# A change to a kernel

A Trainium2 kernel in Tile. Each change is traced through the code before it is run; then its result is given, and at the end why.

## The inputs

From the reference program:

~~~python
D_MODEL = 1024
BATCH = 1
SEQ = 256
DEPTH = 2
N_A = DEPTH // 2
N_B = DEPTH - N_A
H_A = 16
NOPE_A = 64
ROPE_A = 32
V_A = 64
Q_LORA = 768
KV_LORA = 256
WIDTH_A = H_A * V_A
QBLOCK = 128
H_B = 16
HD_B = 64
WIDTH_B = H_B * HD_B
MOBA_BLOCK = 256
MOBA_TOPK = 3
QCHUNK = 8
THETA = 10000.0
LN_EPS = 1e-5
RMS_EPS = 1e-6
ALPHA = (2 * DEPTH) ** 0.25
BETA = (8 * DEPTH) ** (-0.25)
kernel_name = "yoco_mla_moba_gated_deepnorm"
_drawn_inputs = setup_inputs
def setup_inputs(seed: int = 0) -> dict:
    key = jax.random.key(seed)
    ks = jax.random.split(key, 14)
    def nrm(k, shape, fan_in, scale=1.0):
        return jax.random.normal(k, shape, jnp.float32) * (scale * fan_in ** -0.5)
    x = jax.random.normal(ks[0], (BATCH, SEQ, D_MODEL), jnp.float32)
    mla_w_in = nrm(ks[1], (N_A, D_MODEL, Q_LORA + KV_LORA + ROPE_A + WIDTH_A), D_MODEL)
    mla_q_norm = 1.0 + 0.02 * jax.random.normal(ks[2], (N_A, Q_LORA), jnp.float32)
    mla_kv_norm = 1.0 + 0.02 * jax.random.normal(ks[3], (N_A, KV_LORA), jnp.float32)
    mla_w_uq = nrm(ks[4], (N_A, Q_LORA, H_A * (NOPE_A + ROPE_A)), Q_LORA)
    mla_w_ukv = nrm(ks[5], (N_A, KV_LORA, H_A * (NOPE_A + V_A)), KV_LORA)
    mla_w_o = nrm(ks[6], (N_A, WIDTH_A, D_MODEL), WIDTH_A, BETA)
    moba_w_kv = nrm(ks[7], (D_MODEL, 2 * WIDTH_B), D_MODEL)
    moba_w_in = nrm(ks[8], (N_B, D_MODEL, 2 * WIDTH_B), D_MODEL)
    moba_w_o = nrm(ks[9], (N_B, WIDTH_B, D_MODEL), WIDTH_B, BETA)
    ln_g = 1.0 + 0.02 * jax.random.normal(ks[10], (DEPTH, D_MODEL), jnp.float32)
    ln_b = 0.02 * jax.random.normal(ks[11], (DEPTH, D_MODEL), jnp.float32)
    return {"x": x, "mla_w_in": mla_w_in, "mla_q_norm": mla_q_norm, "mla_kv_norm": mla_kv_norm,
            "mla_w_uq": mla_w_uq, "mla_w_ukv": mla_w_ukv, "mla_w_o": mla_w_o,
            "moba_w_kv": moba_w_kv, "moba_w_in": moba_w_in, "moba_w_o": moba_w_o,
            "ln_g": ln_g, "ln_b": ln_b}
def setup_inputs(seed=0):
    import zlib
    import numpy as np
    out = dict(_drawn_inputs(seed))
    spreads = {}
    factors = {'mla_q_norm': 8.0, 'mla_kv_norm': 8.0}
    for name, (base, spread) in spreads.items():
        noise = np.random.default_rng([zlib.crc32(name.encode()), seed]).standard_normal(out[name].shape)
        drawn = base * np.exp(spread * noise) if base else spread * noise
        out[name] = __import__('jax').numpy.asarray(drawn.astype(out[name].dtype))
    for name, factor in factors.items():
        out[name] = (out[name] * factor).astype(out[name].dtype)
    return out
~~~

## The kernel

This version passes the check below.

~~~python
import math
from contextlib import ExitStack
import numpy as np
import concourse.bass as bass
import concourse.tile as tile
from concourse import mybir
from concourse._compat import with_exitstack
F32 = mybir.dt.float32
F32R = mybir.dt.float32r
AF = mybir.ActivationFunctionType
ALU = mybir.AluOpType
P = 128
D = 1024
S = 256
H = 16
NP = 8
THETA = 10000.0
LN_EPS = 1e-5
RMS_EPS = 1e-6
ALPHA = (2 * 2) ** 0.25
SCALE_A = 96.0 ** -0.5
SCALE_B = 64.0 ** -0.5
NEG = -1.0e30
LOOK = 4
RAW_BUFS = 4
HL_BUFS = 8
@with_exitstack
def trunk(ctx, tc, xT, xtok, W, gq, gkv, lng, lnb, cosa, sina, coska, sinka, cosb, sinb, maskd, identd, out):
    nc = tc.nc
    PS = bass.MemoryType.PSUM
    cp = ctx.enter_context(tc.tile_pool(name="cp", bufs=1))
    wp = ctx.enter_context(tc.tile_pool(name="wp", bufs=1))
    tp = ctx.enter_context(tc.tile_pool(name="tp", bufs=2))
    pp = ctx.enter_context(tc.tile_pool(name="pp", bufs=2, space=PS))
    def f(ap):
        return ap.bitcast(F32)
    def bank(tag, bufs=2):
        return pp.tile([P, 512], F32, tag=tag, name=tag, bufs=bufs)
    def round_h(o, i, scale=None):
        if scale is None:
            nc.scalar.copy(o, i)
        else:
            nc.scalar.activation(o, i, AF.Identity, scale=scale)
    def rest_l(o, i, h):
        nc.vector.tensor_tensor(o, i, f(h), op=ALU.subtract)
    nunits = W.shape[0]
    width = [768 if 19 <= u < 23 else 1024 for u in range(nunits)]
    raws, hls = {}, {}
    state = {"raw": 0, "hl": 0}
    def load_raw(u):
        r = wp.tile([P, 1024], F32, tag="raw", name="raw", bufs=RAW_BUFS)
        nc.sync.dma_start(r[:, :width[u]], W[u, :, :width[u]])
        raws[u] = r
    def split_w(u):
        n = width[u]
        h = wp.tile([P, 1024], F32R, tag="wh", name="wh", bufs=HL_BUFS)
        l = wp.tile([P, 1024], F32R, tag="wl", name="wl", bufs=HL_BUFS)
        r = raws.pop(u)
        round_h(h[:, :n], r[:, :n])
        rest_l(l[:, :n], r[:, :n], h[:, :n])
        hls[u] = (h, l)
    def weights(u, look=LOOK):
        while state["hl"] < min(u + 1 + look, nunits):
            split_w(state["hl"])
            state["hl"] += 1
            while state["raw"] < min(state["hl"] + RAW_BUFS, nunits):
                load_raw(state["raw"])
                state["raw"] += 1
        return hls[u]
    xh = cp.tile([P, 8, S], F32R, tag="big_h", name="xh")
    xl = cp.tile([P, 8, S], F32R, tag="big_l", name="xl")
    xraw = []
    for c in range(4):
        if c < 2:
            t = wp.tile([P, 4, S], F32, tag="raw", name="xraw", bufs=RAW_BUFS)
            for d in range(2):
                nc.sync.dma_start(t[:, 2 * d:2 * d + 2, :], xT[:, 4 * c + 2 * d:4 * c + 2 * d + 2, :])
            xraw.append(t)
            load_raw(c)
    state["raw"] = 2
    def const(ap, shape, name, eng=None):
        t = cp.tile(shape, F32, name=name)
        (eng or nc.gpsimd).dma_start(t, ap)
        return t
    gqs = const(gq, [P, 6], "gqs")
    gkvs = const(gkv, [P, 2], "gkvs")
    kas = tp.tile([P, 2, S], F32, tag="z", name="kas", bufs=1)
    nc.gpsimd.dma_start(kas[64:128, 0, :], coska)
    nc.gpsimd.dma_start(kas[64:128, 1, :], sinka)
    coskas, sinkas = kas[:, 0, :], kas[:, 1, :]
    ident = const(identd, [P, P], "ident")
    masks = const(maskd, [P, 384], "masks")
    cosas = const(cosa, [P, S], "cosas")
    sinas = const(sina, [P, 2, S], "sinas")
    cosbs = const(cosb, [P, S], "cosbs")
    sinbs = const(sinb, [P, S], "sinbs")
    xts = cp.tile([P, 2, D], F32, tag="xres", name="xts", bufs=1)
    nc.gpsimd.dma_start(xts, xtok)
    ones = cp.tile([P, P], F32, name="ones")
    nc.vector.memset(ones, 1.0)
    eps_r = cp.tile([P, 1], F32, name="eps_r")
    nc.vector.memset(eps_r, RMS_EPS)
    mhalf = cp.tile([P, 1], F32, name="mhalf")
    nc.vector.memset(mhalf, -0.5)
    for c in range(4):
        xs = xraw[c // 2][:, 2 * (c % 2):2 * (c % 2) + 2, :]
        round_h(xh[:, 2 * c:2 * c + 2, :], xs)
        rest_l(xl[:, 2 * c:2 * c + 2, :], xs, xh[:, 2 * c:2 * c + 2, :])
    def passes(o, ah, al, bh, bl, start, stop, **kw):
        nc.tensor.matmul(o, ah, bh, start=start, stop=False, **kw)
        nc.tensor.matmul(o, ah, bl, start=False, stop=False, **kw)
        nc.tensor.matmul(o, al, bh, start=False, stop=stop, **kw)
    def chunk(o, w, c0, ah, al, ks):
        h, l = w
        n = len(ks)
        for i, k in enumerate(ks):
            cs = slice(c0 + i * P, c0 + (i + 1) * P)
            passes(o, h[:, cs], l[:, cs], ah[:, k, :], al[:, k, :], i == 0, i == n - 1)
    def token_product(banks, u0, nk, ah, al, tok, look=LOOK):
        for k in range(nk):
            h, l = weights(u0 + k, look)
            ts = slice(tok * P, (tok + 1) * P)
            for hf in range(2):
                cs = slice(hf * 512, hf * 512 + 512)
                passes(banks[hf], ah[:, k, ts], al[:, k, ts], h[:, cs], l[:, cs], k == 0, k == nk - 1)
    U_G1, U_KR, U_GA, U_UV, U_QR, U_KQ, U_OA, U_VB, U_B = 0, 8, 9, 17, 19, 23, 31, 39, 47
    g1 = [bank("s"), bank("s"), bank("pt"), bank("pt")]
    for k in range(8):
        h, l = weights(U_G1 + k)
        for c in range(8):
            o = g1[c // 2][:, (c % 2) * S:(c % 2) * S + S]
            cs = slice(c * P, (c + 1) * P)
            passes(o, h[:, cs], l[:, cs], xh[:, k, :], xl[:, k, :],
                   k == 0 and c % 2 == 0, k == 7, skip_group_check=True)
    kvsq = tp.tile([P, 512], F32, tag="t512", name="kvsq")
    nc.scalar.activation(kvsq, g1[0], AF.Square)
    kr_ps = bank("pv", 1)
    chunk(kr_ps[:, :S], weights(U_KR), 0, xh, xl, range(8))
    G = cp.tile([P, 8, S], F32, tag="G", name="G", bufs=1)
    def gate(u, j, n, Gt):
        ps = bank("gate", 1)
        for c in range(n):
            chunk(ps[:, c * S:(c + 1) * S], weights(u + c), 0, gate_h, gate_l, range(8))
        t = tp.tile([P, 512], F32, tag="t512", name="tanh")
        nc.scalar.activation(t[:, :n * S], ps[:, :n * S], AF.Tanh, scale=0.5)
        nc.vector.scalar_tensor_tensor(
            Gt[:, j:j + n, :], t[:, :n * S].rearrange("p (a b) -> p a b", b=S), 1.0,
            ps[:, :n * S].rearrange("p (a b) -> p a b", b=S), op0=ALU.add, op1=ALU.mult)
    gate_h, gate_l = xh, xl
    ss = bank("proj")
    for t in range(2):
        for c in range(2):
            nc.tensor.matmul(ss[:, t:t + 1], kvsq[:, c * S + t * P:c * S + (t + 1) * P], ones[:, 0:1], start=c == 0, stop=c == 1)
    rk = tp.tile([P, 2], F32, tag="rk", name="rk")
    nc.scalar.activation(rk, ss[:, 0:2], AF.Identity, scale=1.0 / 256, bias=eps_r)
    nc.gpsimd.tensor_tensor(rk, rk, mhalf.to_broadcast([P, 2]), op=ALU.pow)
    rbp = bank("proj")
    for t in range(2):
        nc.tensor.matmul(rbp[:, t * P:(t + 1) * P], rk[:, t:t + 1].to_broadcast([P, P]), ident, start=True, stop=True)
    rb = tp.tile([P, S], F32, tag="t256", name="rb")
    nc.scalar.copy(rb, rbp[:, :S])
    ch = cp.tile([P, 8, S], F32R, tag="act_h", name="ch", bufs=1)
    cl = cp.tile([P, 8, S], F32R, tag="act_l", name="cl", bufs=1)
    ckvh, ckvl, cqh, cql = ch[:, 0:2, :], cl[:, 0:2, :], ch[:, 2:8, :], cl[:, 2:8, :]
    for c in range(2):
        t = tp.tile([P, S], F32, tag="t256", name="ckv")
        nc.vector.scalar_tensor_tensor(t, g1[0][:, c * S:(c + 1) * S], gkvs[:, c:c + 1], rb, op0=ALU.mult, op1=ALU.mult)
        round_h(ckvh[:, c, :], t)
        rest_l(ckvl[:, c, :], t, ckvh[:, c, :])
    qsq = cp.tile([P, 6, S], F32, tag="V", name="qsq", bufs=1)
    for b in range(3):
        nc.scalar.activation(qsq[:, 2 * b:2 * b + 2, :], g1[1 + b].rearrange("p (a b) -> p a b", b=S), AF.Square)
        for c in range(2):
            src = g1[1 + b][:, c * S:(c + 1) * S]
            gc = gqs[:, 2 * b + c:2 * b + c + 1]
            round_h(cqh[:, 2 * b + c, :], src, gc)
            nc.vector.scalar_tensor_tensor(cql[:, 2 * b + c, :], src, gc, f(cqh[:, 2 * b + c, :]), op0=ALU.mult, op1=ALU.subtract)
    gate(U_GA, 0, 2, G)
    qs = bank("proj")
    for t in range(2):
        for c in range(6):
            nc.tensor.matmul(qs[:, t:t + 1], qsq[:, c, t * P:(t + 1) * P], ones[:, 0:1], start=c == 0, stop=c == 5)
    sca = cp.tile([P, 2], F32, name="sca")
    nc.scalar.activation(sca, qs[:, 0:2], AF.Identity, scale=1.0 / 768, bias=eps_r)
    nc.gpsimd.tensor_tensor(sca, sca, mhalf.to_broadcast([P, 2]), op=ALU.pow)
    nc.gpsimd.tensor_scalar(sca, sca, -SCALE_A, None, op0=ALU.mult)
    KQ = []
    for j in range(2):
        KQ.append((cp.tile([P, 2, 2, S], F32R, name="kqh%d" % j), cp.tile([P, 2, 2, S], F32R, name="kql%d" % j)))
    t1 = tp.tile([P, S], F32, tag="t256", name="kr1")
    t2 = tp.tile([P, S], F32, tag="t256", name="kr2")
    nc.vector.tensor_tensor(t1[64:96, :], kr_ps[64:96, :S], coskas[64:96, :], op=ALU.mult)
    nc.vector.tensor_tensor(t2[64:96, :], kr_ps[96:128, :S], sinkas[96:128, :], op=ALU.mult)
    nc.vector.tensor_tensor(t1[64:96, :], t1[64:96, :], t2[64:96, :], op=ALU.add)
    for j in range(2):
        for s in range(2):
            round_h(KQ[j][0][64:96, 0, s, :], t1[64:96, :])
            rest_l(KQ[j][1][64:96, 0, s, :], t1[64:96, :], KQ[j][0][64:96, 0, s, :])
    for j in range(1, 4):
        gate(U_GA + 2 * j, 2 * j, 2, G)
    V = cp.tile([P, 2, H, P], F32R, tag="V", name="V", bufs=1)
    def value_evac(Vt, banks, tok):
        for hf in range(2):
            src = banks[hf].rearrange("p (a b) -> p a b", b=64)
            hs = slice(8 * hf, 8 * hf + 8)
            round_h(Vt[:, tok, hs, 0:64], src)
            rest_l(Vt[:, tok, hs, 64:128], src, Vt[:, tok, hs, 0:64])
    for tok in range(2):
        banks = [bank("proj"), bank("proj")]
        token_product(banks, U_UV, 2, ckvh, ckvl, tok)
        value_evac(V, banks, tok)
    QR = []
    for g in range(2):
        ps = bank("proj")
        for ab in range(2):
            chunk(ps[:, ab * S:(ab + 1) * S], weights(U_QR + 2 * g + ab), 0, cqh, cql, range(6))
        p3 = ps.rearrange("p (a b) -> p a b", b=S)
        t1 = tp.tile([P, 2, S], F32, tag="t512", name="qr1")
        t2 = tp.tile([P, 2, S], F32, tag="t512b", name="qr2")
        nc.vector.tensor_tensor(t1, p3, cosas[:, None, :].to_broadcast([P, 2, S]), op=ALU.mult)
        nc.vector.tensor_tensor(t2, p3, sinas, op=ALU.mult)
        for ab in range(2):
            nc.gpsimd.tensor_tensor(t1[:, ab, :], t1[:, ab, :], t2[:, 1 - ab, :], op=ALU.add)
        qr = cp.tile([P, 2, 2, S], F32R, tag="m%d" % g, name="qr%d" % g, bufs=1)
        qh, ql = qr[:, 0], qr[:, 1]
        round_h(qh, t1)
        rest_l(ql, t1, qh)
        QR.append((qh, ql))
    def kq_mla(p):
        w = weights(U_KQ + p)
        ps = bank("proj")
        chunk(ps[:, :S], w, 0, ckvh, ckvl, range(2))
        chunk(ps[:, S:], w, 2 * P, cqh, cql, range(6))
        kh, kl = KQ[p % 2]
        p3 = ps.rearrange("p (a b) -> p a b", b=S)
        for s in range(2):
            src = p3[64 * s:64 * s + 64]
            round_h(kh[0:64, :, s, :], src)
            rest_l(kl[0:64, :, s, :], src, kh[0:64, :, s, :])
        g, pp4 = p // 4, p % 4
        for i in range(2):
            dst = KQ[p % 2][i]
            srcq = QR[g][i]
            for s in range(2):
                r0 = 32 * pp4 + 16 * s
                for ab in range(2):
                    nc.sync.dma_start(f(dst[64 + 16 * ab:80 + 16 * ab, 1, s, :]), f(srcq[r0:r0 + 16, ab, :]))
    def scores(heads, scale):
        Ps = []
        for (kh, kl, qh, ql) in heads:
            ps = bank("s")
            passes(ps[:, 0:S], qh[:, P:S], ql[:, P:S], kh, kl, True, True)
            passes(ps[:, S:S + P], qh[:, 0:P], ql[:, 0:P], kh[:, 0:P], kl[:, 0:P], True, True)
            e = tp.tile([P, 384], F32, tag="e", name="e", bufs=3)
            st = tp.tile([P, 6], F32, tag="st", name="st", bufs=4)
            for b, cs in ((0, slice(0, S)), (1, slice(S, S + P))):
                nc.vector.tensor_tensor_reduce(e[:, cs], ps[:, cs], masks[:, cs], scale=scale[b], scalar=3.0e38,
                                               op0=ALU.add, op1=ALU.min, accum_out=st[:, b:b + 1])
                nc.scalar.activation(e[:, cs], e[:, cs], AF.Exp, bias=st[:, b:b + 1], scale=-1.0, accum_out=st[:, 2 + b:3 + b])
            nc.vector.reciprocal(st[:, 4:6], st[:, 2:4])
            for b, cs in ((0, slice(0, S)), (1, slice(S, S + P))):
                nc.gpsimd.tensor_scalar(e[:, cs], e[:, cs], st[:, 4 + b:5 + b], 0.5, op0=ALU.mult, op1=ALU.mult)
            Ps.append(e)
        return Ps
    def transp(Ps):
        r = []
        for e in Ps:
            pt = bank("pt")
            for i, c0 in enumerate((S, 0, P)):
                nc.tensor.transpose(pt[:, i * P:(i + 1) * P], e[:, c0:c0 + P], ident)
            th = tp.tile([P, 384], F32R, tag="pth", name="pth", bufs=3)
            tl = tp.tile([P, 384], F32R, tag="ptl", name="ptl", bufs=3)
            round_h(th, pt[:, :384])
            rest_l(tl, pt[:, :384], th)
            r.append((th, tl))
        return r
    def values(p, pts, Vt, Gt, ogh, ogl):
        ps = bank("pv", 1)
        oa = tp.tile([P, S], F32, tag="oa", name="oa")
        ob = tp.tile([P, S], F32, tag="ob", name="ob")
        for s in range(2):
            th, tl = pts[s]
            c = s * S
            v0, v1 = Vt[:, 0, 2 * p + s, :], Vt[:, 1, 2 * p + s, :]
            nc.tensor.matmul(ps[:, c:c + S], v0, th[:, 0:S], start=True, stop=False, skip_group_check=True)
            nc.tensor.matmul(ps[:, c:c + S], v0, tl[:, 0:S], start=False, stop=False, skip_group_check=True)
            nc.tensor.matmul(ps[:, c + P:c + S], v1, th[:, S:S + P], start=False, stop=False, skip_group_check=True)
            nc.tensor.matmul(ps[:, c + P:c + S], v1, tl[:, S:S + P], start=False, stop=True, skip_group_check=True)
        for s in range(2):
            c = s * S
            rs = slice(64 * s, 64 * s + 64)
            nc.scalar.copy(ob[rs, :], ps[64:128, c:c + S])
            nc.vector.tensor_tensor(oa[rs, :], ps[0:64, c:c + S], ob[rs, :], op=ALU.add)
        nc.gpsimd.tensor_tensor(oa, oa, Gt[:, p, :], op=ALU.mult)
        round_h(ogh[:, p, :], oa)
        rest_l(ogl[:, p, :], oa, ogh[:, p, :])
    ogh = cp.tile([P, 8, S], F32R, tag="big_h", name="ogh")
    ogl = cp.tile([P, 8, S], F32R, tag="big_l", name="ogl")
    def heads_mla(p):
        kh, kl = KQ[p % 2]
        return [(kh[0:96, 0, s, :], kl[0:96, 0, s, :], kh[0:96, 1, s, :], kl[0:96, 1, s, :]) for s in range(2)]
    kq_mla(0)
    kq_mla(1)
    sc_a = [sca[:, 1:2], sca[:, 0:1]]
    prev = None
    for i in range(8):
        Ps = scores(heads_mla(i), sc_a)
        if i + 2 < 8:
            kq_mla(i + 2)
        if prev is not None:
            values(i - 1, prev, V, G, ogh, ogl)
        prev = transp(Ps)
    weights(U_OA + 2)
    values(7, prev, V, G, ogh, ogl)
    def load_ln(layer):
        gb = cp.tile([P, D], F32, tag="m0", name="lng", bufs=1)
        bb = cp.tile([P, D], F32, tag="m1", name="lnb", bufs=1)
        nc.sync.dma_start(gb, lng[layer:layer + 1, :].to_broadcast([P, D]))
        nc.sync.dma_start(bb, lnb[layer:layer + 1, :].to_broadcast([P, D]))
        return gb, bb
    def layer_norm(banks, res, dst, gb, bb):
        z = tp.tile([P, D], F32, tag="z", name="z", bufs=1)
        st = tp.tile([P, 2, 6], F32, tag="bst", name="bst")
        mv = tp.tile([P, 4], F32, tag="mv", name="mv")
        for hf in range(2):
            cs = slice(hf * 512, hf * 512 + 512)
            nc.vector.scalar_tensor_tensor(z[:, cs], res[:, cs], ALPHA, banks[hf], op0=ALU.mult, op1=ALU.add)
            nc.vector.bn_stats(st[:, hf, :], z[:, cs])
        nc.vector.bn_aggr(mv[:, 0:2], st)
        nc.gpsimd.tensor_scalar(mv[:, 2:3], mv[:, 1:2], LN_EPS, None, op0=ALU.add)
        nc.gpsimd.tensor_tensor(mv[:, 3:4], mv[:, 2:3], mhalf, op=ALU.pow)
        for hf in range(2):
            cs = slice(hf * 512, hf * 512 + 512)
            nc.vector.scalar_tensor_tensor(z[:, cs], z[:, cs], mv[:, 0:1], gb[:, cs], op0=ALU.subtract, op1=ALU.mult)
            nc.vector.scalar_tensor_tensor(dst[:, cs], z[:, cs], mv[:, 3:4], bb[:, cs], op0=ALU.mult, op1=ALU.add)
    x1 = xts
    x1h = cp.tile([P, 8, S], F32R, tag="act_h", name="x1h", bufs=1)
    x1l = cp.tile([P, 8, S], F32R, tag="act_l", name="x1l", bufs=1)
    gb, bb = load_ln(0)
    def x1_transposes(tok):
        for q in range(2):
            pt = bank("pt")
            for i in range(4):
                c = 4 * q + i
                nc.tensor.transpose(pt[:, i * P:(i + 1) * P], x1[:, tok, c * P:(c + 1) * P], ident)
            src = pt.rearrange("p (a b) -> p a b", b=P)
            hd = x1h[:, 4 * q:4 * q + 4, tok * P:(tok + 1) * P]
            round_h(hd, src)
            rest_l(x1l[:, 4 * q:4 * q + 4, tok * P:(tok + 1) * P], src, hd)
    b0 = [bank("proj"), bank("proj")]
    token_product(b0, U_OA, 8, ogh, ogl, 0, 2)
    b1 = [bank("s"), bank("s")]
    token_product(b1, U_OA, 8, ogh, ogl, 1)
    layer_norm(b0, xts[:, 0, :], x1[:, 0, :], gb, bb)
    x1_transposes(0)
    VB = cp.tile([P, 2, H, P], F32R, tag="V", name="VB", bufs=1)
    b0 = [bank("proj"), bank("proj")]
    token_product(b0, U_VB, 8, x1h, x1l, 0, 0)
    layer_norm(b1, xts[:, 1, :], x1[:, 1, :], gb, bb)
    x1_transposes(1)
    value_evac(VB, b0, 0)
    b1 = [bank("proj"), bank("proj")]
    token_product(b1, U_VB, 8, x1h, x1l, 1)
    value_evac(VB, b1, 1)
    gb, bb = load_ln(1)
    cos2 = cosbs[:, None, :].to_broadcast([P, 2, S])
    sin2 = sinbs[:, None, :].to_broadcast([P, 2, S])
    U_KB, U_QB, U_GB, u = [0] * 8, [0] * 8, [0] * 8, U_B
    for p in range(2):
        U_KB[p], U_QB[p] = u, u + 1
        u += 2
    for i in range(8):
        if i + 2 < 8:
            U_KB[i + 2], U_QB[i + 2] = u, u + 1
            u += 2
        U_GB[i] = u
        u += 1
    U_OB = u
    def kq_moba(p):
        ps = bank("proj")
        chunk(ps[:, :S], weights(U_KB[p]), 0, x1h, x1l, range(8))
        chunk(ps[:, S:], weights(U_QB[p]), 0, x1h, x1l, range(8))
        p3 = ps.rearrange("p (a b) -> p a b", b=S)
        t1 = tp.tile([P, 2, S], F32, tag="t512", name="r1")
        rot = tp.tile([P, 2, S], F32, tag="t512b", name="rot")
        nc.vector.tensor_tensor(t1, p3, cos2, op=ALU.mult)
        for a in range(4):
            s = a ^ 1
            nc.scalar.copy(rot[32 * a:32 * a + 32], p3[32 * s:32 * s + 32])
        nc.gpsimd.tensor_tensor(rot, rot, sin2, op=ALU.mult)
        nc.gpsimd.tensor_tensor(t1, t1, rot, op=ALU.add)
        kh, kl = (t[:, :, 0, :] for t in KQ[p % 2])
        round_h(kh, t1)
        rest_l(kl, t1, kh)
        return kh, kl
    def heads_moba(kq):
        kh, kl = kq
        return [tuple(t[64 * s:64 * s + 64, j, :] for j in (0, 1) for t in (kh, kl)) for s in range(2)]
    gate_h, gate_l = x1h, x1l
    G2 = cp.tile([P, 8, S], F32, tag="G", name="G2", bufs=1)
    ogh2 = cp.tile([P, 8, S], F32R, tag="big_h", name="ogh2")
    ogl2 = cp.tile([P, 8, S], F32R, tag="big_l", name="ogl2")
    kqs = {0: kq_moba(0), 1: kq_moba(1)}
    sc_b = [-SCALE_B, -SCALE_B]
    prev = None
    for i in range(8):
        Ps = scores(heads_moba(kqs.pop(i)), sc_b)
        if i + 2 < 8:
            kqs[i + 2] = kq_moba(i + 2)
        gate(U_GB[i], i, 1, G2)
        if prev is not None:
            values(i - 1, prev, VB, G2, ogh2, ogl2)
        prev = transp(Ps)
    weights(U_OB + 2)
    values(7, prev, VB, G2, ogh2, ogl2)
    b0 = [bank("proj"), bank("proj")]
    token_product(b0, U_OB, 8, ogh2, ogl2, 0, 2)
    b1 = [bank("s"), bank("s")]
    token_product(b1, U_OB, 8, ogh2, ogl2, 1)
    for tok, bk in ((0, b0), (1, b1)):
        layer_norm(bk, x1[:, tok, :], x1[:, tok, :], gb, bb)
        nc.sync.dma_start(out[tok], x1[:, tok, :])
def _tables(dim):
    inv = (np.float32(THETA) ** (-np.arange(0, dim, 2, dtype=np.float32) / np.float32(dim))).astype(np.float32)
    ang = np.arange(S, dtype=np.float32)[:, None] * inv[None, :]
    return np.cos(ang).astype(np.float32).T, np.sin(ang).astype(np.float32).T
def _units(a):
    w_in = a["mla_w_in"][0]
    uq = a["mla_w_uq"][0].reshape(768, H, 96)
    ukv = a["mla_w_ukv"][0].reshape(256, H, 128)
    wkv, win = a["moba_w_kv"], a["moba_w_in"][0]
    def feat(w):
        k = w.shape[0] // P
        return w.reshape(k, P, w.shape[1]).transpose(1, 0, 2).reshape(P, -1)
    units = []
    g1 = np.concatenate([w_in[:, 768:1024], w_in[:, :768]], axis=1)
    units += [g1[k * P:(k + 1) * P] for k in range(8)]
    kr = w_in[:, 1024:1056]
    kr = np.concatenate([kr, kr[:, 16:], kr[:, :16]], axis=1)
    units.append(feat(np.concatenate([kr, kr], axis=1)))
    gate = w_in[:, 1056:]
    units += [feat(gate[:, c * P:(c + 1) * P]) for c in range(8)]
    uv = ukv[:, :, 64:].reshape(256, 1024)
    units += [uv[k * P:(k + 1) * P] for k in range(2)]
    for g in range(2):
        for ab in range(2):
            r = uq[:, 8 * g:8 * g + 8, 64 + 16 * ab:80 + 16 * ab].reshape(768, P)
            r = feat(r)
            units.append(np.concatenate([r, r[:, :256]], axis=1))
    for p in range(8):
        k = ukv[:, 2 * p:2 * p + 2, :64].reshape(256, P)
        q = uq[:, 2 * p:2 * p + 2, :64].reshape(768, P)
        units.append(np.concatenate([feat(k), feat(q)], axis=1))
    wo = a["mla_w_o"][0]
    units += [wo[k * P:(k + 1) * P] for k in range(8)]
    wv = wkv[:, 1024:]
    units += [wv[k * P:(k + 1) * P] for k in range(8)]
    def kq(p):
        return [feat(wkv[:, p * P:(p + 1) * P]), feat(win[:, p * P:(p + 1) * P])]
    units += kq(0) + kq(1)
    for i in range(8):
        if i + 2 < 8:
            units += kq(i + 2)
        units.append(feat(win[:, 1024 + i * P:1024 + (i + 1) * P]))
    wo = a["moba_w_o"][0]
    units += [wo[k * P:(k + 1) * P] for k in range(8)]
    return np.ascontiguousarray(np.stack(units))
def kernel(**inputs):
    import concourse.bacc as bacc
    from concourse.bass_utils import run_bass_kernel_spmd
    a = {k: np.asarray(v) for k, v in inputs.items()}
    x = a["x"][0]
    ca, sa = _tables(32)
    cb, sb = _tables(64)
    tri = np.where(np.arange(P)[None, :] <= np.arange(P)[:, None], 0.0, NEG).astype(np.float32)
    arrays = {
        "xT": x.T.reshape(8, P, S).transpose(1, 0, 2),
        "xtok": x.reshape(2, P, D).transpose(1, 0, 2),
        "W": _units(a),
        "gq": a["mla_q_norm"][0].reshape(6, P).T,
        "gkv": a["mla_kv_norm"][0].reshape(2, P).T,
        "lng": a["ln_g"],
        "lnb": a["ln_b"],
        "cosa": np.tile(ca, (8, 1)),
        "sina": np.stack([np.tile(sa, (8, 1)), -np.tile(sa, (8, 1))], axis=1),
        "coska": np.concatenate([ca, ca, ca, ca], axis=0),
        "sinka": np.concatenate([-sa, sa, -sa, sa], axis=0),
        "cosb": np.tile(cb, (4, 1)),
        "sinb": np.concatenate([-sb, sb, -sb, sb], axis=0),
        "mask": np.concatenate([np.zeros((P, P), np.float32), tri, tri], axis=1),
        "ident": np.eye(P, dtype=np.float32),
    }
    arrays = {k: np.ascontiguousarray(v, dtype=np.float32) for k, v in arrays.items()}
    nc = bacc.Bacc("TRN2", target_bir_lowering=False, num_devices=1)
    args = [nc.dram_tensor("in_" + k, v.shape, F32, kind="ExternalInput").ap() for k, v in arrays.items()]
    args.append(nc.dram_tensor("out_0", (2, P, D), F32, kind="ExternalOutput").ap())
    with tile.TileContext(nc, schedule_with_timeline_sim=True) as tc:
        trunk(tc, *args)
    r = run_bass_kernel_spmd(nc, [{"in_" + k: v for k, v in arrays.items()}], core_ids=[0])
    return r.results[0]["out_0"].reshape(1, S, D)
~~~

## The check

Each version is built for the chip and then run in the instruction-level simulator with its race detector on. The run must end, and the outputs must be finite and agree with the reference within bounds. A version can fail by a data race, a semaphore race, a deadlock, NaN or inf, wrong values, a read of memory that it has not written, or a refusal by the build. The simulator fills memory that was never written with NaN and refuses most reads of bytes that still belong to an earlier tile. Tile gives a tile its slot at its first write; tiles of one tag take their slots in the order in which the code first writes them, while other ready work may be reordered; a deadlock over slots is found when the kernel is built.

## Change 1, to the kernel above

~~~diff
--- before.py
+++ after.py
@@ -21,9 +21,32 @@
 SCALE_A = 96.0 ** -0.5
 SCALE_B = 64.0 ** -0.5
 NEG = -1.0e30
+GATES_FIRST = 2
+def _order():
+    o = [("g1", k) for k in range(8)] + [("kr", 0)]
+    o += [("ga", c) for c in range(GATES_FIRST)]
+    o += [("qr", c) for c in range(4)] + [("kq", 0), ("kq", 1), ("uv", 0), ("uv", 1)]
+    g = GATES_FIRST
+    for i in range(8):
+        if i + 2 < 8:
+            o.append(("kq", i + 2))
+        if g < 8:
+            o.append(("ga", g))
+            g += 1
+    o += [("oa", k) for k in range(8)] + [("vb", k) for k in range(8)]
+    o += [("kb", 0), ("qb", 0), ("kb", 1), ("qb", 1)]
+    for i in range(8):
+        if i + 2 < 8:
+            o += [("kb", i + 2), ("qb", i + 2)]
+        o.append(("gb", i))
+    o += [("ob", k) for k in range(8)]
+    return o
+ORDER = _order()
 LOOK = 4
 RAW_BUFS = 4
-HL_BUFS = 8
+HL_BUFS = 7
+G_BUFS = 5
+LAG = 5
 @with_exitstack
 def trunk(ctx, tc, xT, xtok, W, gq, gkv, lng, lnb, cosa, sina, coska, sinka, cosb, sinb, maskd, identd, out):
     nc = tc.nc
@@ -44,7 +67,7 @@
     def rest_l(o, i, h):
         nc.vector.tensor_tensor(o, i, f(h), op=ALU.subtract)
     nunits = W.shape[0]
-    width = [768 if 19 <= u < 23 else 1024 for u in range(nunits)]
+    width = [768 if n == "qr" else 1024 for n, _ in ORDER]
     raws, hls = {}, {}
     state = {"raw": 0, "hl": 0}
     def load_raw(u):
@@ -67,8 +90,8 @@
                 load_raw(state["raw"])
                 state["raw"] += 1
         return hls[u]
-    xh = cp.tile([P, 8, S], F32R, tag="big_h", name="xh")
-    xl = cp.tile([P, 8, S], F32R, tag="big_l", name="xl")
+    xh = cp.tile([P, 8, S], F32R, tag="x_h", name="xh")
+    xl = cp.tile([P, 8, S], F32R, tag="x_l", name="xl")
     xraw = []
     for c in range(4):
         if c < 2:
@@ -84,19 +107,17 @@
         return t
     gqs = const(gq, [P, 6], "gqs")
     gkvs = const(gkv, [P, 2], "gkvs")
-    kas = tp.tile([P, 2, S], F32, tag="z", name="kas", bufs=1)
+    kas = tp.tile([P, 2, S], F32, tag="t512", name="kas")
     nc.gpsimd.dma_start(kas[64:128, 0, :], coska)
     nc.gpsimd.dma_start(kas[64:128, 1, :], sinka)
     coskas, sinkas = kas[:, 0, :], kas[:, 1, :]
     ident = const(identd, [P, P], "ident")
-    masks = const(maskd, [P, 384], "masks")
+    masks = const(maskd, [P, S], "masks")
     cosas = const(cosa, [P, S], "cosas")
-    sinas = const(sina, [P, 2, S], "sinas")
+    sinas = const(sina, [P, S], "sinas")
     cosbs = const(cosb, [P, S], "cosbs")
     sinbs = const(sinb, [P, S], "sinbs")
-    xts = cp.tile([P, 2, D], F32, tag="xres", name="xts", bufs=1)
-    nc.gpsimd.dma_start(xts, xtok)
-    ones = cp.tile([P, P], F32, name="ones")
+    ones = cp.tile([P, 1], F32, name="ones")
     nc.vector.memset(ones, 1.0)
     eps_r = cp.tile([P, 1], F32, name="eps_r")
     nc.vector.memset(eps_r, RMS_EPS)
@@ -116,17 +137,29 @@
         for i, k in enumerate(ks):
             cs = slice(c0 + i * P, c0 + (i + 1) * P)
             passes(o, h[:, cs], l[:, cs], ah[:, k, :], al[:, k, :], i == 0, i == n - 1)
-    def token_product(banks, u0, nk, ah, al, tok, look=LOOK):
-        for k in range(nk):
-            h, l = weights(u0 + k, look)
-            ts = slice(tok * P, (tok + 1) * P)
-            for hf in range(2):
-                cs = slice(hf * 512, hf * 512 + 512)
-                passes(banks[hf], ah[:, k, ts], al[:, k, ts], h[:, cs], l[:, cs], k == 0, k == nk - 1)
-    U_G1, U_KR, U_GA, U_UV, U_QR, U_KQ, U_OA, U_VB, U_B = 0, 8, 9, 17, 19, 23, 31, 39, 47
+    def token_product(banks, name, nk, ah, al, tok, k, look):
+        h, l = weights(U[name, k], look)
+        ts = slice(tok * P, (tok + 1) * P)
+        for hf in range(2):
+            cs = slice(hf * 512, hf * 512 + 512)
+            passes(banks[hf], ah[:, k, ts], al[:, k, ts], h[:, cs], l[:, cs], k == 0, k == nk - 1)
+    def token_products(name, nk, ah, al, tags, lag, done):
+        banks = [None, None]
+        for i in range(nk + lag):
+            for tok in range(2):
+                k = i - lag * tok
+                if 0 <= k < nk:
+                    if k == 0:
+                        banks[tok] = [bank(tags[tok]), bank(tags[tok])]
+                    token_product(banks[tok], name, nk, ah, al, tok, k, max(0, HL_BUFS - 2 - lag) if nk > 2 else LOOK)
+                    if k == nk - 1:
+                        done(tok, banks[tok])
+    U = {}
+    for n, (name, idx) in enumerate(ORDER):
+        U[name, idx] = n
     g1 = [bank("s"), bank("s"), bank("pt"), bank("pt")]
     for k in range(8):
-        h, l = weights(U_G1 + k)
+        h, l = weights(U["g1", k])
         for c in range(8):
             o = g1[c // 2][:, (c % 2) * S:(c % 2) * S + S]
             cs = slice(c * P, (c + 1) * P)
@@ -135,17 +168,16 @@
     kvsq = tp.tile([P, 512], F32, tag="t512", name="kvsq")
     nc.scalar.activation(kvsq, g1[0], AF.Square)
     kr_ps = bank("pv", 1)
-    chunk(kr_ps[:, :S], weights(U_KR), 0, xh, xl, range(8))
-    G = cp.tile([P, 8, S], F32, tag="G", name="G", bufs=1)
-    def gate(u, j, n, Gt):
+    chunk(kr_ps[:, :S], weights(U["kr", 0]), 0, xh, xl, range(8))
+    Gs = {}
+    def gate(name, j):
         ps = bank("gate", 1)
-        for c in range(n):
-            chunk(ps[:, c * S:(c + 1) * S], weights(u + c), 0, gate_h, gate_l, range(8))
-        t = tp.tile([P, 512], F32, tag="t512", name="tanh")
-        nc.scalar.activation(t[:, :n * S], ps[:, :n * S], AF.Tanh, scale=0.5)
-        nc.vector.scalar_tensor_tensor(
-            Gt[:, j:j + n, :], t[:, :n * S].rearrange("p (a b) -> p a b", b=S), 1.0,
-            ps[:, :n * S].rearrange("p (a b) -> p a b", b=S), op0=ALU.add, op1=ALU.mult)
+        chunk(ps[:, :S], weights(U[name, j]), 0, gate_h, gate_l, range(8))
+        t = tp.tile([P, S], F32, tag="t256", name="tanh")
+        nc.scalar.activation(t, ps[:, :S], AF.Tanh, scale=0.5)
+        g = tp.tile([P, S], F32, tag="G", name="G", bufs=G_BUFS)
+        nc.vector.scalar_tensor_tensor(g, t, 1.0, ps[:, :S], op0=ALU.add, op1=ALU.mult)
+        Gs[j] = g
     gate_h, gate_l = xh, xl
     ss = bank("proj")
     for t in range(2):
@@ -175,7 +207,8 @@
             gc = gqs[:, 2 * b + c:2 * b + c + 1]
             round_h(cqh[:, 2 * b + c, :], src, gc)
             nc.vector.scalar_tensor_tensor(cql[:, 2 * b + c, :], src, gc, f(cqh[:, 2 * b + c, :]), op0=ALU.mult, op1=ALU.subtract)
-    gate(U_GA, 0, 2, G)
+    for j in range(GATES_FIRST):
+        gate("ga", j)
     qs = bank("proj")
     for t in range(2):
         for c in range(6):
@@ -186,7 +219,8 @@
     nc.gpsimd.tensor_scalar(sca, sca, -SCALE_A, None, op0=ALU.mult)
     KQ = []
     for j in range(2):
-        KQ.append((cp.tile([P, 2, 2, S], F32R, name="kqh%d" % j), cp.tile([P, 2, 2, S], F32R, name="kql%d" % j)))
+        t = cp.tile([P, 2, 2, 2, S], F32R, name="kq%d" % j)
+        KQ.append((t[:, :, :, 0, :], t[:, :, :, 1, :], t))
     t1 = tp.tile([P, S], F32, tag="t256", name="kr1")
     t2 = tp.tile([P, S], F32, tag="t256", name="kr2")
     nc.vector.tensor_tensor(t1[64:96, :], kr_ps[64:96, :S], coskas[64:96, :], op=ALU.mult)
@@ -196,55 +230,39 @@
         for s in range(2):
             round_h(KQ[j][0][64:96, 0, s, :], t1[64:96, :])
             rest_l(KQ[j][1][64:96, 0, s, :], t1[64:96, :], KQ[j][0][64:96, 0, s, :])
-    for j in range(1, 4):
-        gate(U_GA + 2 * j, 2 * j, 2, G)
-    V = cp.tile([P, 2, H, P], F32R, tag="V", name="V", bufs=1)
-    def value_evac(Vt, banks, tok):
-        for hf in range(2):
-            src = banks[hf].rearrange("p (a b) -> p a b", b=64)
-            hs = slice(8 * hf, 8 * hf + 8)
-            round_h(Vt[:, tok, hs, 0:64], src)
-            rest_l(Vt[:, tok, hs, 64:128], src, Vt[:, tok, hs, 0:64])
-    for tok in range(2):
-        banks = [bank("proj"), bank("proj")]
-        token_product(banks, U_UV, 2, ckvh, ckvl, tok)
-        value_evac(V, banks, tok)
     QR = []
     for g in range(2):
         ps = bank("proj")
         for ab in range(2):
-            chunk(ps[:, ab * S:(ab + 1) * S], weights(U_QR + 2 * g + ab), 0, cqh, cql, range(6))
+            chunk(ps[:, ab * S:(ab + 1) * S], weights(U["qr", 2 * g + ab]), 0, cqh, cql, range(6))
         p3 = ps.rearrange("p (a b) -> p a b", b=S)
         t1 = tp.tile([P, 2, S], F32, tag="t512", name="qr1")
         t2 = tp.tile([P, 2, S], F32, tag="t512b", name="qr2")
         nc.vector.tensor_tensor(t1, p3, cosas[:, None, :].to_broadcast([P, 2, S]), op=ALU.mult)
-        nc.vector.tensor_tensor(t2, p3, sinas, op=ALU.mult)
+        nc.vector.tensor_tensor(t2, p3, sinas[:, None, :].to_broadcast([P, 2, S]), op=ALU.mult)
         for ab in range(2):
-            nc.gpsimd.tensor_tensor(t1[:, ab, :], t1[:, ab, :], t2[:, 1 - ab, :], op=ALU.add)
+            nc.gpsimd.tensor_tensor(t1[:, ab, :], t1[:, ab, :], t2[:, 1 - ab, :], op=ALU.add if ab else ALU.subtract)
         qr = cp.tile([P, 2, 2, S], F32R, tag="m%d" % g, name="qr%d" % g, bufs=1)
-        qh, ql = qr[:, 0], qr[:, 1]
+        qh, ql = qr[:, :, 0, :], qr[:, :, 1, :]
         round_h(qh, t1)
         rest_l(ql, t1, qh)
-        QR.append((qh, ql))
+        QR.append(qr)
     def kq_mla(p):
-        w = weights(U_KQ + p)
+        w = weights(U["kq", p])
         ps = bank("proj")
         chunk(ps[:, :S], w, 0, ckvh, ckvl, range(2))
         chunk(ps[:, S:], w, 2 * P, cqh, cql, range(6))
-        kh, kl = KQ[p % 2]
+        kh, kl, _ = KQ[p % 2]
         p3 = ps.rearrange("p (a b) -> p a b", b=S)
         for s in range(2):
             src = p3[64 * s:64 * s + 64]
             round_h(kh[0:64, :, s, :], src)
             rest_l(kl[0:64, :, s, :], src, kh[0:64, :, s, :])
         g, pp4 = p // 4, p % 4
-        for i in range(2):
-            dst = KQ[p % 2][i]
-            srcq = QR[g][i]
-            for s in range(2):
-                r0 = 32 * pp4 + 16 * s
-                for ab in range(2):
-                    nc.sync.dma_start(f(dst[64 + 16 * ab:80 + 16 * ab, 1, s, :]), f(srcq[r0:r0 + 16, ab, :]))
+        for ab in range(2):
+            dst = KQ[p % 2][2][64 + 16 * ab:80 + 16 * ab, 1].rearrange("i s h t -> i s (h t)")
+            src = QR[g][32 * pp4:32 * pp4 + 32, ab].rearrange("(s i) h t -> i s (h t)", i=16)
+            nc.sync.dma_start(f(dst), f(src))
     def scores(heads, scale):
         Ps = []
         for (kh, kl, qh, ql) in heads:
@@ -254,7 +272,7 @@
             e = tp.tile([P, 384], F32, tag="e", name="e", bufs=3)
             st = tp.tile([P, 6], F32, tag="st", name="st", bufs=4)
             for b, cs in ((0, slice(0, S)), (1, slice(S, S + P))):
-                nc.vector.tensor_tensor_reduce(e[:, cs], ps[:, cs], masks[:, cs], scale=scale[b], scalar=3.0e38,
+                nc.vector.tensor_tensor_reduce(e[:, cs], ps[:, cs], masks[:, S - (cs.stop - cs.start):], scale=scale[b], scalar=3.0e38,
                                                op0=ALU.add, op1=ALU.min, accum_out=st[:, b:b + 1])
                 nc.scalar.activation(e[:, cs], e[:, cs], AF.Exp, bias=st[:, b:b + 1], scale=-1.0, accum_out=st[:, 2 + b:3 + b])
             nc.vector.reciprocal(st[:, 4:6], st[:, 2:4])
@@ -274,7 +292,7 @@
             rest_l(tl, pt[:, :384], th)
             r.append((th, tl))
         return r
-    def values(p, pts, Vt, Gt, ogh, ogl):
+    def values(p, pts, Vt, ogh, ogl):
         ps = bank("pv", 1)
         oa = tp.tile([P, S], F32, tag="oa", name="oa")
         ob = tp.tile([P, S], F32, tag="ob", name="ob")
@@ -291,35 +309,45 @@
             rs = slice(64 * s, 64 * s + 64)
             nc.scalar.copy(ob[rs, :], ps[64:128, c:c + S])
             nc.vector.tensor_tensor(oa[rs, :], ps[0:64, c:c + S], ob[rs, :], op=ALU.add)
-        nc.gpsimd.tensor_tensor(oa, oa, Gt[:, p, :], op=ALU.mult)
+        nc.gpsimd.tensor_tensor(oa, oa, Gs.pop(p), op=ALU.mult)
         round_h(ogh[:, p, :], oa)
         rest_l(ogl[:, p, :], oa, ogh[:, p, :])
     ogh = cp.tile([P, 8, S], F32R, tag="big_h", name="ogh")
     ogl = cp.tile([P, 8, S], F32R, tag="big_l", name="ogl")
     def heads_mla(p):
-        kh, kl = KQ[p % 2]
+        kh, kl, _ = KQ[p % 2]
         return [(kh[0:96, 0, s, :], kl[0:96, 0, s, :], kh[0:96, 1, s, :], kl[0:96, 1, s, :]) for s in range(2)]
     kq_mla(0)
     kq_mla(1)
+    V = cp.tile([P, 2, H, P], F32R, tag="V", name="V", bufs=1)
+    def value_evac(Vt, banks, tok):
+        for hf in range(2):
+            src = banks[hf].rearrange("p (a b) -> p a b", b=64)
+            hs = slice(8 * hf, 8 * hf + 8)
+            round_h(Vt[:, tok, hs, 0:64], src)
+            rest_l(Vt[:, tok, hs, 64:128], src, Vt[:, tok, hs, 0:64])
+    token_products("uv", 2, ckvh, ckvl, ("proj", "proj"), 2, lambda tok, bk: value_evac(V, bk, tok))
     sc_a = [sca[:, 1:2], sca[:, 0:1]]
     prev = None
     for i in range(8):
         Ps = scores(heads_mla(i), sc_a)
         if i + 2 < 8:
             kq_mla(i + 2)
+        if i + GATES_FIRST < 8:
+            gate("ga", i + GATES_FIRST)
         if prev is not None:
-            values(i - 1, prev, V, G, ogh, ogl)
+            values(i - 1, prev, V, ogh, ogl)
         prev = transp(Ps)
-    weights(U_OA + 2)
-    values(7, prev, V, G, ogh, ogl)
+    weights(U["oa", 2])
+    values(7, prev, V, ogh, ogl)
     def load_ln(layer):
-        gb = cp.tile([P, D], F32, tag="m0", name="lng", bufs=1)
-        bb = cp.tile([P, D], F32, tag="m1", name="lnb", bufs=1)
+        gb = cp.tile([P, D], F32, tag="lng", name="lng", bufs=1)
+        bb = cp.tile([P, D], F32, tag="lnb", name="lnb", bufs=1)
         nc.sync.dma_start(gb, lng[layer:layer + 1, :].to_broadcast([P, D]))
         nc.sync.dma_start(bb, lnb[layer:layer + 1, :].to_broadcast([P, D]))
         return gb, bb
     def layer_norm(banks, res, dst, gb, bb):
-        z = tp.tile([P, D], F32, tag="z", name="z", bufs=1)
+        z = dst
         st = tp.tile([P, 2, 6], F32, tag="bst", name="bst")
         mv = tp.tile([P, 4], F32, tag="mv", name="mv")
         for hf in range(2):
@@ -333,53 +361,38 @@
             cs = slice(hf * 512, hf * 512 + 512)
             nc.vector.scalar_tensor_tensor(z[:, cs], z[:, cs], mv[:, 0:1], gb[:, cs], op0=ALU.subtract, op1=ALU.mult)
             nc.vector.scalar_tensor_tensor(dst[:, cs], z[:, cs], mv[:, 3:4], bb[:, cs], op0=ALU.mult, op1=ALU.add)
-    x1 = xts
     x1h = cp.tile([P, 8, S], F32R, tag="act_h", name="x1h", bufs=1)
     x1l = cp.tile([P, 8, S], F32R, tag="act_l", name="x1l", bufs=1)
     gb, bb = load_ln(0)
+    x1 = [cp.tile([P, D], F32, tag="m%d" % t, name="x1_%d" % t, bufs=1) for t in range(2)]
+    xts = []
+    for t in range(2):
+        xt = wp.tile([P, D], F32, tag="raw", name="xt", bufs=RAW_BUFS)
+        nc.sync.dma_start(xt, xtok[:, t, :])
+        xts.append(xt)
     def x1_transposes(tok):
         for q in range(2):
             pt = bank("pt")
             for i in range(4):
                 c = 4 * q + i
-                nc.tensor.transpose(pt[:, i * P:(i + 1) * P], x1[:, tok, c * P:(c + 1) * P], ident)
+                nc.tensor.transpose(pt[:, i * P:(i + 1) * P], x1[tok][:, c * P:(c + 1) * P], ident)
             src = pt.rearrange("p (a b) -> p a b", b=P)
             hd = x1h[:, 4 * q:4 * q + 4, tok * P:(tok + 1) * P]
             round_h(hd, src)
             rest_l(x1l[:, 4 * q:4 * q + 4, tok * P:(tok + 1) * P], src, hd)
-    b0 = [bank("proj"), bank("proj")]
-    token_product(b0, U_OA, 8, ogh, ogl, 0, 2)
-    b1 = [bank("s"), bank("s")]
-    token_product(b1, U_OA, 8, ogh, ogl, 1)
-    layer_norm(b0, xts[:, 0, :], x1[:, 0, :], gb, bb)
-    x1_transposes(0)
+    def finish_a(tok, bk):
+        layer_norm(bk, xts[tok], x1[tok], gb, bb)
+        x1_transposes(tok)
+    token_products("oa", 8, ogh, ogl, ("proj", "s"), LAG, finish_a)
     VB = cp.tile([P, 2, H, P], F32R, tag="V", name="VB", bufs=1)
-    b0 = [bank("proj"), bank("proj")]
-    token_product(b0, U_VB, 8, x1h, x1l, 0, 0)
-    layer_norm(b1, xts[:, 1, :], x1[:, 1, :], gb, bb)
-    x1_transposes(1)
-    value_evac(VB, b0, 0)
-    b1 = [bank("proj"), bank("proj")]
-    token_product(b1, U_VB, 8, x1h, x1l, 1)
-    value_evac(VB, b1, 1)
+    token_products("vb", 8, x1h, x1l, ("proj", "proj"), LAG, lambda tok, bk: value_evac(VB, bk, tok))
     gb, bb = load_ln(1)
     cos2 = cosbs[:, None, :].to_broadcast([P, 2, S])
     sin2 = sinbs[:, None, :].to_broadcast([P, 2, S])
-    U_KB, U_QB, U_GB, u = [0] * 8, [0] * 8, [0] * 8, U_B
-    for p in range(2):
-        U_KB[p], U_QB[p] = u, u + 1
-        u += 2
-    for i in range(8):
-        if i + 2 < 8:
-            U_KB[i + 2], U_QB[i + 2] = u, u + 1
-            u += 2
-        U_GB[i] = u
-        u += 1
-    U_OB = u
     def kq_moba(p):
         ps = bank("proj")
-        chunk(ps[:, :S], weights(U_KB[p]), 0, x1h, x1l, range(8))
-        chunk(ps[:, S:], weights(U_QB[p]), 0, x1h, x1l, range(8))
+        chunk(ps[:, :S], weights(U["kb", p]), 0, x1h, x1l, range(8))
+        chunk(ps[:, S:], weights(U["qb", p]), 0, x1h, x1l, range(8))
         p3 = ps.rearrange("p (a b) -> p a b", b=S)
         t1 = tp.tile([P, 2, S], F32, tag="t512", name="r1")
         rot = tp.tile([P, 2, S], F32, tag="t512b", name="rot")
@@ -389,7 +402,7 @@
             nc.scalar.copy(rot[32 * a:32 * a + 32], p3[32 * s:32 * s + 32])
         nc.gpsimd.tensor_tensor(rot, rot, sin2, op=ALU.mult)
         nc.gpsimd.tensor_tensor(t1, t1, rot, op=ALU.add)
-        kh, kl = (t[:, :, 0, :] for t in KQ[p % 2])
+        kh, kl = (t[:, :, 0, :] for t in KQ[p % 2][:2])
         round_h(kh, t1)
         rest_l(kl, t1, kh)
         return kh, kl
@@ -397,7 +410,6 @@
         kh, kl = kq
         return [tuple(t[64 * s:64 * s + 64, j, :] for j in (0, 1) for t in (kh, kl)) for s in range(2)]
     gate_h, gate_l = x1h, x1l
-    G2 = cp.tile([P, 8, S], F32, tag="G", name="G2", bufs=1)
     ogh2 = cp.tile([P, 8, S], F32R, tag="big_h", name="ogh2")
     ogl2 = cp.tile([P, 8, S], F32R, tag="big_l", name="ogl2")
     kqs = {0: kq_moba(0), 1: kq_moba(1)}
@@ -407,19 +419,16 @@
         Ps = scores(heads_moba(kqs.pop(i)), sc_b)
         if i + 2 < 8:
             kqs[i + 2] = kq_moba(i + 2)
-        gate(U_GB[i], i, 1, G2)
+        gate("gb", i)
         if prev is not None:
-            values(i - 1, prev, VB, G2, ogh2, ogl2)
+            values(i - 1, prev, VB, ogh2, ogl2)
         prev = transp(Ps)
-    weights(U_OB + 2)
-    values(7, prev, VB, G2, ogh2, ogl2)
-    b0 = [bank("proj"), bank("proj")]
-    token_product(b0, U_OB, 8, ogh2, ogl2, 0, 2)
-    b1 = [bank("s"), bank("s")]
-    token_product(b1, U_OB, 8, ogh2, ogl2, 1)
-    for tok, bk in ((0, b0), (1, b1)):
-        layer_norm(bk, x1[:, tok, :], x1[:, tok, :], gb, bb)
-        nc.sync.dma_start(out[tok], x1[:, tok, :])
+    weights(U["ob", 2])
+    values(7, prev, VB, ogh2, ogl2)
+    def finish_b(tok, bk):
+        layer_norm(bk, x1[tok], x1[tok], gb, bb)
+        nc.sync.dma_start(out[tok], x1[tok])
+    token_products("ob", 8, ogh2, ogl2, ("proj", "s"), LAG, finish_b)
 def _tables(dim):
     inv = (np.float32(THETA) ** (-np.arange(0, dim, 2, dtype=np.float32) / np.float32(dim))).astype(np.float32)
     ang = np.arange(S, dtype=np.float32)[:, None] * inv[None, :]
@@ -432,38 +441,33 @@
     def feat(w):
         k = w.shape[0] // P
         return w.reshape(k, P, w.shape[1]).transpose(1, 0, 2).reshape(P, -1)
-    units = []
     g1 = np.concatenate([w_in[:, 768:1024], w_in[:, :768]], axis=1)
-    units += [g1[k * P:(k + 1) * P] for k in range(8)]
     kr = w_in[:, 1024:1056]
     kr = np.concatenate([kr, kr[:, 16:], kr[:, :16]], axis=1)
-    units.append(feat(np.concatenate([kr, kr], axis=1)))
+    kr = np.concatenate([kr, kr], axis=1)
     gate = w_in[:, 1056:]
-    units += [feat(gate[:, c * P:(c + 1) * P]) for c in range(8)]
     uv = ukv[:, :, 64:].reshape(256, 1024)
-    units += [uv[k * P:(k + 1) * P] for k in range(2)]
-    for g in range(2):
-        for ab in range(2):
-            r = uq[:, 8 * g:8 * g + 8, 64 + 16 * ab:80 + 16 * ab].reshape(768, P)
-            r = feat(r)
-            units.append(np.concatenate([r, r[:, :256]], axis=1))
-    for p in range(8):
-        k = ukv[:, 2 * p:2 * p + 2, :64].reshape(256, P)
-        q = uq[:, 2 * p:2 * p + 2, :64].reshape(768, P)
-        units.append(np.concatenate([feat(k), feat(q)], axis=1))
-    wo = a["mla_w_o"][0]
-    units += [wo[k * P:(k + 1) * P] for k in range(8)]
-    wv = wkv[:, 1024:]
-    units += [wv[k * P:(k + 1) * P] for k in range(8)]
-    def kq(p):
-        return [feat(wkv[:, p * P:(p + 1) * P]), feat(win[:, p * P:(p + 1) * P])]
-    units += kq(0) + kq(1)
-    for i in range(8):
-        if i + 2 < 8:
-            units += kq(i + 2)
-        units.append(feat(win[:, 1024 + i * P:1024 + (i + 1) * P]))
-    wo = a["moba_w_o"][0]
-    units += [wo[k * P:(k + 1) * P] for k in range(8)]
+    woa, wob, wv = a["mla_w_o"][0], a["moba_w_o"][0], wkv[:, 1024:]
+    def rows(w, k):
+        return w[k * P:(k + 1) * P]
+    def cols(w, c):
+        return feat(w[:, c * P:(c + 1) * P])
+    def unit(name, i):
+        if name == "qr":
+            g, ab = divmod(i, 2)
+            r = feat(uq[:, 8 * g:8 * g + 8, 64 + 16 * ab:80 + 16 * ab].reshape(768, P))
+            return np.concatenate([r, r[:, :256]], axis=1)
+        if name == "kq":
+            k = ukv[:, 2 * i:2 * i + 2, :64].reshape(256, P)
+            q = uq[:, 2 * i:2 * i + 2, :64].reshape(768, P)
+            return np.concatenate([feat(k), feat(q)], axis=1)
+        return {
+            "g1": lambda: rows(g1, i), "kr": lambda: feat(kr), "ga": lambda: cols(gate, i),
+            "uv": lambda: rows(uv, i), "oa": lambda: rows(woa, i), "vb": lambda: rows(wv, i),
+            "kb": lambda: cols(wkv, i), "qb": lambda: cols(win, i),
+            "gb": lambda: cols(win, 8 + i), "ob": lambda: rows(wob, i),
+        }[name]()
+    units = [unit(n, i) for n, i in ORDER]
     return np.ascontiguousarray(np.stack(units))
 def kernel(**inputs):
     import concourse.bacc as bacc
@@ -482,12 +486,12 @@
         "lng": a["ln_g"],
         "lnb": a["ln_b"],
         "cosa": np.tile(ca, (8, 1)),
-        "sina": np.stack([np.tile(sa, (8, 1)), -np.tile(sa, (8, 1))], axis=1),
+        "sina": np.tile(sa, (8, 1)),
         "coska": np.concatenate([ca, ca, ca, ca], axis=0),
         "sinka": np.concatenate([-sa, sa, -sa, sa], axis=0),
         "cosb": np.tile(cb, (4, 1)),
         "sinb": np.concatenate([-sb, sb, -sb, sb], axis=0),
-        "mask": np.concatenate([np.zeros((P, P), np.float32), tri, tri], axis=1),
+        "mask": np.concatenate([np.zeros((P, P), np.float32), tri], axis=1),
         "ident": np.eye(P, dtype=np.float32),
     }
     arrays = {k: np.ascontiguousarray(v, dtype=np.float32) for k, v in arrays.items()}
~~~

### Trace

**Step 1. Hunks in order.**
- `ORDER` replaces numeric unit offsets. `HL_BUFS` goes 8→7, with `G_BUFS = 5` and `LAG = 5` new.
- `width` is taken from the names.
- `xh/xl` move to tags `x_h/x_l`; `kas` moves from `z` to `t512`.
- `masks`, `sinas` and `ones` shrink, and the preload of `xts` is removed.
- `token_product` now does one k. `token_products` interleaves two tokens at a lag; tags `proj`, `s`.
- `gate` handles one unit and writes a rotating `G` tile; its tanh moves to `t256`.
- `KQ` becomes one tile per parity, `QR` is interleaved, and the rope copies become two DMAs per pair.
- `uv` moves after `kq_mla(1)`.
- The score mask is sliced from its tail.
- `lng/lnb` get own tags, `x1` takes `m0/m1`, the residual takes `raw`, and `z = dst`.
- `oa`, `vb` and `ob` go through `token_products`.
- Host packing, `sina` and `mask` follow.

**Step 2. Unit order against use.** Do the uses follow `ORDER`? They run g1, kr, ga0, ga1, qr0..3, kq0, kq1, uv0, uv1, then for each i kq(i+2) and ga(i+2), then oa and vb. The calls occur in that sequence, and `U[name, idx] = n` maps each name to its position. `unit(name, i)` packs by the same list. For `gb`, `cols(win, 8 + i)` equals column 1024 + 128i. The names close.

**Step 3. Space, in KiB per partition.**
- cp: x 16, ident 0.5, masks 1, four tables 4, act 16, V 16, kq 16, m 8, big 16, ln 8. That gives 101.5.
- wp: raw 16, wh 28, wl 28. That gives 72.
- tp: t512 4, t512b 4, t256 2, e/pth/ptl 13.5, oa/ob 4, G 5. That gives 32.5.

The sum is 206 KiB, or 210944 bytes. Small tiles padded to 32 bytes add about 576, giving 211520. Against about 208 KiB it fits.

**Step 4. kas in `t512`.** The first writes are kas, kvsq, qr1(g=0), qr1(g=1). The third needs the slot of kas or kvsq. Both have their last readers earlier in the code: the `ss` matmuls for kvsq, and the two `kr_ps` products for kas. No cycle arises.

**Step 5. Gates and G.** Gates 0 and 1 are written before the loop. Trip i writes gate i+2, then `values(i-1)` pops gate i-1. At i=3, gates 2..5 are live, four tiles under five slots. In the second half, `gate("gb", i)` is written before `values(i - 1)` pops its entry, so two are live. Tanh in `t256` follows rb and ckv, whose readers are earlier, and precedes kr1/kr2. It closes.

**Step 6. Signs and masks.** Formerly t2[:,0] held +sin and t2[:,1] held -sin. Row 0 added t2[:,1], so it was a·cos - b·sin; it is now `subtract` with +sin. Row 1 added +a·sin and still does. For the mask, the first slice has length 256 and reads `masks[:, 0:]`, zeros and tri. The second has length 128 and reads `masks[:, 128:]`, tri. Both match the old table.

**Step 7. Rope DMA.** The source is `QR[g][32 * pp4:32 * pp4 + 32, ab].rearrange("(s i) h t -> i s (h t)", i=16)`. Dimension i steps one partition and s steps sixteen. The Trainium skill's DMA rules say that an SBUF-side pattern whose later dim steps partitions builds but mis-addresses on the chip, because the partition comes from dim 0 only. The s=1 share would then come from bytes further along the same partitions. The destination keeps s as a free dim and is regular. This is a real suspicion for wrong values. Whether the simulator follows the chip here is not in the printed lines, and it matters only if the build finishes.

**Step 8. `uv` through `token_products`.** nk=2, lag=2. i=0,1 run tok 0 and `done(0)` comes at i=1; tok 1 begins at i=2. The two `proj` banks are evacuated before tok 1's banks are needed. No overlap exists.

**Step 9. `oa`.** Before it, `weights(U["oa", 2])` with look 4 carries the splits through oa6, so oa0..oa6 are seven tiles in seven slots. In the product the look is `max(0, HL_BUFS - 2 - lag)` = 0. oa7 is split at i=7 and needs oa0's slot. oa0's last reader is tok 1, k=0 at i=5. Tok 1 writes the `s` banks while tok 0 holds `proj`, so it can run. oa7 gets its slot, tok 0 finishes and `finish_a(0)` frees `proj`.

The residual tiles hold two of four `raw` slots. The other two still cycle, because each split frees a raw tile without needing a later load.

**Step 10. `vb`, by hand.** Tags are `("proj", "proj")`, nk=8, LAG=5, look 0. `bank` gives `proj` two slots.
- i=0: tok 0 writes its two `proj` tiles. They stay held until `value_evac` in `done(0)`, after k=7.
- i=1..4: vb1..vb4 are split and tok 0 accumulates.
- i=5: vb5 is split. Tok 1, k=0 asks for two more `proj` tiles. Both slots are held, so its first matmul must wait for tok 0's evacuation.
- i=6: vb6 is split, and tok 0 k=6 can be moved ahead of the stalled tok 1 work.
- i=7: `split_w` needs slots in `wh` and `wl` for vb7.

Can reordering carry tok 0 to its end? Seven slots hold vb0..vb6 once all oa tiles are gone. Each of vb0..vb6 has a reader in tok 1, at i = k+5. None can be released until tok 1 runs.

**Step 11. Closing the circle.** vb7's tile waits for vb0's release. vb0 waits for tok 1 k=0. Tok 1 k=0 waits for `proj`. `proj` waits for `value_evac(VB, bk, 0)`, which reads the result of tok 0 k=7. That matmul reads vb7. No line breaks this ring: no second tag is used, and `HL_BUFS = 7` is one short of the eight units. Tiles of one tag are first written in code order, so vb7 cannot take an earlier tile's place. The ring does not depend on timing.

**Step 12. `ob`.** Its tags are `("proj", "s")`, the same shape as step 9, so it would run. `z = dst` aliases element for element; with `res` the same tile, each pass reads the same index that it writes.

**Step 13. Weighing.** The slot cycle in `vb` is certain on every schedule and is met while the kernel is being built. The partition-stepping rope DMA of step 7 would show only in a later run, unless a builder check refused it, and no printed line shows such a check. Space fits. The forecast is a deadlock over the `wh`/`wl` and `proj` slots, found by the build.

Verdict before the run: it deadlocks (chance of passing: 3 in 100).

### Result

The version deadlocked.

~~~text
DeadlockException: Deadlock detected!
Tile wh_2050 (needed by I-2052, InstTensorCopy from kernel.py::64) is waiting for a slot of tag 'wh' (without tag= or offset=, a tile's tag is its name) of pool 'wp' (bufs=7); all of that tag's slots are held by wh_1952, wh_1964, wh_1976, wh_1988, wh_2000, wh_2012, wh_2032.
Tile proj_2024 (needed by I-2026, InstMatmult from kernel.py::131) is waiting for a slot of tag 'proj' (without tag= or offset=, a tile's tag is its name) of pool 'pp' (bufs=2); all of that tag's slots are held by proj_1950, proj_1951.
Tile raw_2054 (needed by I-2055, InstDMACopy from kernel.py::75) is waiting for a slot of tag 'raw' (without tag= or offset=, a tile's tag is its name) of pool 'wp' (bufs=4); all of that tag's slots are held by raw_1992, raw_2004, raw_2016, raw_2036.
If the tiles on a line above must be live at the same time, raise bufs= for their tag or give some of them another tag.
  line 501, in kernel: with tile.TileContext(nc, schedule_with_timeline_sim=True) as tc:
~~~

## Trying a fix

Steps 10 and 11 found it: `wh_2050` is vb7, the seven `wh` holders are vb0..vb6, `proj_2024` is token 1's bank, and `raw_2054` merely follows. Token 1 needs its own banks, `s`. Step 7's partition-stepping source is mended too, one DMA per s.

~~~diff
--- before.py
+++ after.py
@@ -261,7 +261,9 @@
         g, pp4 = p // 4, p % 4
         for ab in range(2):
-            dst = KQ[p % 2][2][64 + 16 * ab:80 + 16 * ab, 1].rearrange("i s h t -> i s (h t)")
-            src = QR[g][32 * pp4:32 * pp4 + 32, ab].rearrange("(s i) h t -> i s (h t)", i=16)
-            nc.sync.dma_start(f(dst), f(src))
+            for s in range(2):
+                r0 = 32 * pp4 + 16 * s
+                dst = KQ[p % 2][2][64 + 16 * ab:80 + 16 * ab, 1, s]
+                src = QR[g][r0:r0 + 16, ab]
+                nc.sync.dma_start(f(dst), f(src))
     def scores(heads, scale):
         Ps = []
@@ -386,5 +388,5 @@
     token_products("oa", 8, ogh, ogl, ("proj", "s"), LAG, finish_a)
     VB = cp.tile([P, 2, H, P], F32R, tag="V", name="VB", bufs=1)
-    token_products("vb", 8, x1h, x1l, ("proj", "proj"), LAG, lambda tok, bk: value_evac(VB, bk, tok))
+    token_products("vb", 8, x1h, x1l, ("proj", "s"), LAG, lambda tok, bk: value_evac(VB, bk, tok))
     gb, bb = load_ln(1)
     cos2 = cosbs[:, None, :].to_broadcast([P, 2, S])
~~~

Token 1's first `vb` matmuls need only the `s` banks, which `layer_norm` of `oa` token 1 frees earlier in the code. They release vb0, so vb7 gets its slot. PSUM stays at 2+2+1+1+2 = 8 banks, and SBUF is unchanged. Four rope DMAs per pair, each with partitions in dim 0 only, fill the same region. The MoBA loop and `ob` lie beyond the old stop and could hide a second fault, but their slot order closes by hand. Chance of passing: 87 in 100.

The patched version passed the check.

The run confirms that the ring is gone and that no later fault stops the check; it does not test the DMA split alone, and the patched version was not run on a chip. The patch cures the ring. It gives up the two-DMA copy, now four, and `scores` must wait for token 1's evacuation of `s`; `pt` was another place. "need only the `s` banks" is false: `ah[:, k, ts]` also needs `x1_transposes(1)`.

## Why change 1 failed

The deciding rule comes from the code and the message: a build cannot proceed when all slots of a tag are held by tiles whose release depends on the waiting tiles. Before the change, token 0 was finished and evacuated before token 1 took its `proj` tiles, and `HL_BUFS = 8` kept all eight `vb` units live until token 1 had read them.

On a chip. The build stops while the instructions are being ordered, so no program exists and nothing reaches a chip.

The trace in hindsight. The forecast was right. Steps 10 and 11 decided it, and they hold. Step 1 gives the tags of `token_products` as `proj`, `s`; that is so for `oa` and `ob` only, since `uv` and `vb` pass `("proj", "proj")`, as step 10 reads for `vb`. The space total recounts to 206 KiB plus 576 bytes, under 208 KiB, and the build complained of slots rather than space.

Step 7 named a suspected second fault, the source view `"(s i) h t -> i s (h t)"`. The kernel before change 1 does not have it, because its copies use one 16-partition slice per `s`. The failing version stopped before that view was ever run, and the patched version removed it together with the ring. So no run shows what the simulator makes of it. The Trainium skill's page "DMA: Bandwidth & Descriptors" supports mending it: the partition comes from dim 0 only. Step 7 rightly left the simulator's behaviour open.

To carry over. When two accumulations that share weight tiles are interleaved at a lag, check that the later one can get its PSUM slots while the earlier one still holds its own. Otherwise the weight pool must hold every unit until the earlier accumulation ends.
